# A change to a kernel

A Trainium2 kernel in Tile. Each change is traced through the code before it is run; then its result is given, and at the end why.

## The inputs

From the reference program:

~~~python
D_MODEL = 1024
BATCH = 1
SEQ = 512
DEPTH = 1
D_INNER = 2 * D_MODEL
D_ATTN = D_INNER // 2
D_SSM = D_INNER - D_ATTN
SB_HEAD_DIM = 64
SB_HEADS = D_ATTN // SB_HEAD_DIM
SSM_HEAD_DIM = 64
SSM_HEADS = D_SSM // SSM_HEAD_DIM
SSM_GROUPS = 2
SSM_STATE = 128
CONV_WIDTH = 4
SSD_CHUNK = 128
Q_BLOCK = 128
NORM_EPS = 1e-6
D_XBC = D_SSM + 2 * SSM_GROUPS * SSM_STATE
D_PROJ = 4 * D_ATTN + D_XBC + SSM_HEADS + D_SSM
DT_MIN = 1e-3
DT_MAX = 1e-1
CHUNK = 64
RET_HEADS = 4
RET_QK_DIM = 256
RET_V_DIM = 256
RET_QK = RET_HEADS * RET_QK_DIM
RET_V = RET_HEADS * RET_V_DIM
POOL_WINDOWS = (2, 4, 8, 16)
POOL_GROUPS = 4
POOL_GROUP_DIM = 256
POOL_WIDTH = POOL_GROUPS * POOL_GROUP_DIM
N_BRANCH = 2
IN_WIDTH = 2 * RET_QK + 2 * RET_V + POOL_WIDTH + N_BRANCH * D_MODEL
D_FF = 2816
ROPE_BASE = 10000.0
FFN_RES_WEIGHT = 0.5
_drawn_inputs = setup_inputs
def setup_inputs(seed=0):
    out = dict(first_inputs(seed))
    for name, value in second_inputs(seed + 1).items():
        if name != "x":
            out[name + "_2"] = value
    return out
def setup_inputs(seed=0):
    import zlib
    import numpy as np
    out = dict(_drawn_inputs(seed))
    spreads = {}
    factors = {'conv_b': 6.617,
     'd_skip': 3.422,
     'norm_ffn1_2': 5.904,
     'norm_mix_2': 3.879,
     'gate_bias_2': 8.0,
     'pool_scale_2': 19.307,
     'norm_ffn2_2': 34.146,
     'norm_final_2': 24.101}
    for name, (base, spread) in spreads.items():
        noise = np.random.default_rng([zlib.crc32(name.encode()), seed]).standard_normal(out[name].shape)
        drawn = base * np.exp(spread * noise) if base else spread * noise
        out[name] = jnp.asarray(drawn.astype(out[name].dtype))
    for name, factor in factors.items():
        out[name] = (out[name] * factor).astype(out[name].dtype)
    return out
~~~

## The kernel

This version passes the check below.

~~~python
import math
from collections import deque
from contextlib import ExitStack
import numpy as np
import concourse.bass as bass
import concourse.tile as tile
from concourse import mybir
F32 = mybir.dt.float32
F32R = mybir.dt.float32r
AF = mybir.ActivationFunctionType
ALU = mybir.AluOpType
PSUM = bass.MemoryType.PSUM
DRAM = bass.MemoryType.DRAM
P = 128
S = 512
D = 1024
KD = D // P
EPS = 1e-6
NEG = -1.0e30
FF = 2816
NF = FF // P
FH = NF // 2
ZC = (0, 346, 692, 1040)
SLOTS = (55, 16, 4)
WARM = (10, 18, 8, 5)
VEC = {}
def _vec_layout():
    n = 0
    for name, w in (
        ("gin", 8), ("bsh", 8), ("bsc", 8), ("bgt", 8), ("cw0", 12), ("cw1", 12), ("cw2", 12),
        ("cw3", 12), ("cb", 12), ("sbg", 8), ("ssg", 8), ("gf", 8), ("g1", 8), ("gm", 8), ("gb0", 8),
        ("gb1", 8), ("ps", 8), ("g2", 8), ("gfin", 8), ("dtb", 16), ("alog", 16), ("dsk", 16),
    ):
        VEC[name] = (n, w)
        n += w
    return n
NVEC = _vec_layout()
def program(tc, A, out, dump=None):
    nc = tc.nc
    PE, ACT, DVE, POOL, SP = nc.tensor, nc.scalar, nc.vector, nc.gpsimd, nc.sync
    es = ExitStack()
    cst = es.enter_context(tc.tile_pool(name="cst", bufs=1))
    sml = es.enter_context(tc.tile_pool(name="sml", bufs=2))
    act = es.enter_context(tc.tile_pool(name="act", bufs=A["_slots"][0]))
    wk = es.enter_context(tc.tile_pool(name="wk", bufs=A["_slots"][1]))
    wr = es.enter_context(tc.tile_pool(name="wr", bufs=4))
    wh = es.enter_context(tc.tile_pool(name="wh", bufs=3))
    wl = es.enter_context(tc.tile_pool(name="wl", bufs=3))
    pp = es.enter_context(tc.tile_pool(name="pp", bufs=8, space=PSUM))
    dr = es.enter_context(tc.tile_pool(name="dr", bufs=1, space=DRAM))
    es.enter_context(tc.manual_schedule(engines={mybir.EngineType.PE}))
    uid = [0]
    def nm(s):
        uid[0] += 1
        return f"{s}_{uid[0]}"
    def a(dt=F32, name="a", shape=(P, S)):
        return act.tile(list(shape), dt, tag="a", name=nm(name))
    def k_(dt=F32, name="k", shape=(P, S)):
        return wk.tile(list(shape), dt, tag="k", name=nm(name))
    def tbl(shape=(P, S)):
        return sml.tile(list(shape), F32, tag="tb", name=nm("tb"), bufs=A["_slots"][2])
    def small(shape, name, dt=F32, bufs=2):
        return sml.tile(list(shape), dt, tag=name, name=nm(name), bufs=bufs)
    def const(shape, name, dt=F32):
        return cst.tile(list(shape), dt, tag=name, name=name)
    def ps_(name="ps"):
        return pp.tile([P, S], F32, tag="p", name=nm(name))
    def after(later, earlier):
        tc.add_manual_dep(
            later.ins, earlier.ins.name,
            mybir.DependencyInfo(mybir.DependencyClass.Sync, mybir.DependencyReason.DATA), reason="order of loads")
    def mm(o, l, r, start, stop):
        PE.matmul(o, l, r, start=start, stop=stop)
    def mm3(o, w, x, start, stop):
        mm(o, w[0], x[0], start, False)
        mm(o, w[0], x[1], False, False)
        mm(o, w[1], x[0], False, stop)
    def cp(o, i, scale=None):
        if scale is None:
            ACT.copy(o, i)
        else:
            ACT.activation(o, i, AF.Copy, scale=scale)
    def lo(l, src, h, scale=None):
        if scale is None:
            return DVE.tensor_sub(l, src, h.bitcast(F32))
        return DVE.scalar_tensor_tensor(l, src, scale, h.bitcast(F32), op0=ALU.mult, op1=ALU.subtract)
    def split_into(h, l, src, scale=None):
        cp(h, src, scale)
        return lo(l, src, h, scale)
    def split(src, scale=None, name="s"):
        h, l = a(F32R, name + "h"), a(F32R, name + "l")
        split_into(h, l, src, scale)
        return h, l
    def wload(ap, n, dep=None, order=None):
        r = wr.tile([P, 1024], F32, tag="wr", name=nm("wr"))
        d = SP.dma_start(r[:, :n], ap)
        if dep is not None:
            after(d, dep)
        h = wh.tile([P, 1024], F32R, tag="wh", name=nm("wh"))
        l = wl.tile([P, 1024], F32R, tag="wl", name=nm("wl"))
        i = ACT.copy(h[:, :n], r[:, :n])
        j = DVE.tensor_sub(l[:, :n], r[:, :n], h[:, :n].bitcast(F32))
        if order is not None:
            after(i, order[0])
            after(j, order[1])
        return h, l
    class Stream:
        def __init__(self, ap, units):
            self.ap, self.units, self.i, self.cur = ap, units, 0, None
        def next(self):
            c, o = divmod(self.i, 8)
            if o == 0:
                n = 128 * min(8, self.units - self.i)
                self.cur = wload(self.ap[c, :, :n], n)
            self.i += 1
            return tuple(t[:, o * 128 : o * 128 + 128] for t in self.cur)
    queue = deque()
    def adv(n=10**9):
        while n > 0 and queue:
            try:
                n -= next(queue[0])
            except StopIteration:
                queue.popleft()
    def drain(job):
        while job in queue:
            adv(1)
    def put(job):
        queue.append(job)
        return job
    def proj(stream, xs, fin):
        ps = ps_("mp")
        for k, x in enumerate(xs):
            mm3(ps, stream.next(), x, k == 0, k == len(xs) - 1)
            yield 1
        fin(ps)
    def modeb(aps, n, xs, fin, side=None):
        pss = [ps_("mb") for _ in range(4)]
        for kk, ap in enumerate(aps):
            w = wload(ap, 2 * n)
            if side is not None:
                side(kk)
            for t in range(4):
                for k2 in range(2):
                    k = 2 * kk + k2
                    xh, xl = (x[:, t * P : (t + 1) * P] for x in xs[k])
                    h, l = (u[:, k2 * n : (k2 + 1) * n] for u in w)
                    o = pss[t][:, :n]
                    mm(o, xh, h, k == 0, False)
                    mm(o, xh, l, False, False)
                    mm(o, xl, h, False, k == KD - 1)
                if kk == len(aps) - 1:
                    fin(t, pss[t])
                yield 2
    crow = const([1, D], "crow")
    SP.dma_start(crow, A["c"])
    vec = const([P, NVEC], "vec")
    SP.dma_start(vec, A["vec"])
    cm = const([P, 320], "cm")
    SP.dma_start(cm, A["cm"])
    ident, triu = cm[:, 0:128], cm[:, 128:256]
    def V(name, j=None, w=1):
        b, n = VEC[name]
        return vec[:, b : b + n] if j is None else vec[:, b + j : b + j + w]
    ones = const([P, P], "ones")
    POOL.memset(ones, 1.0)
    mhalf = const([P, 4], "mhalf")
    POOL.memset(mhalf, -0.5)
    zcol = const([P, 1], "zcol")
    POOL.memset(zcol, 0.0)
    def colsum(sq, more=None, cols=range(4), pc=None):
        if pc is None:
            pc = ps_("pc")
        for j in cols:
            ts = [sq[:, j * P : (j + 1) * P]]
            if more is not None:
                ts.append(more[:, (j - cols[0]) * P : (j - cols[0] + 1) * P])
            for n, t in enumerate(ts):
                mm(pc[:, j : j + 1], t, ones[:, 0:1], n == 0, n == len(ts) - 1)
        return pc[:, 0:4]
    def rsq(src, inv_n, name="rc", dst=None):
        n = src.shape[1]
        t = small([P, 4], name + "t")[:, 0:n]
        DVE.tensor_scalar(t, src, inv_n, EPS, op0=ALU.mult, op1=ALU.add)
        r = small([P, 4], name)[:, 0:n] if dst is None else dst
        POOL.tensor_tensor(r, t, mhalf[:, 0:n], op=ALU.pow)
        return r
    def bcast(col, order=None):
        n = col.shape[1]
        dg = k_(F32, "dg")[:, : n * P]
        i = DVE.tensor_tensor(
            dg.rearrange("p (j t) -> p j t", j=n),
            ident.unsqueeze(1).to_broadcast([P, n, P]),
            col.unsqueeze(2).to_broadcast([P, n, P]), op=ALU.mult)
        if order is not None:
            after(i, order[0])
            after(order[1], i)
        pb = ps_("pb")[:, : n * P]
        mm(pb, ones, dg, True, True)
        return pb
    def sbuf(pb, name="rb", scale=None):
        r = a(F32, name)
        if scale is None:
            ACT.copy(r, pb)
        else:
            ACT.mul(r, pb, scale)
        return r
    def square(src, scale=None, name="sq"):
        t = k_(F32, name)
        if scale is None:
            ACT.activation(t, src, AF.Square)
        else:
            ACT.activation(t, src, AF.Square, scale=scale)
        return t
    def accum(acc, t, eng=DVE):
        if acc is None:
            return t
        n = k_(F32, "ssq")
        eng.tensor_add(n, acc, t)
        return n
    warm = ps_("warm")
    def warmup(n):
        for _ in range(n):
            mm(warm[:, 0:P], ones, ones, True, True)
    warmup(WARM[0])
    cact = const([P, D], "cact")
    silus = []
    for n in range(2):
        pb = ps_("pb")
        mm(pb, ones[0:1, :], crow[:, 512 * n : 512 * n + 512], True, True)
        silus.append(ACT.activation(cact[:, 512 * n : 512 * n + 512], pb, AF.Silu))
    bsc1 = const([P, 8], "bsc1")
    DVE.tensor_scalar(bsc1, V("bsc"), 1.0, None, op0=ALU.add)
    def matvec(src, col, dep=None):
        w = wr.tile([P, D], F32, tag="wr", name=nm("wa"))
        d = SP.dma_start(w, src)
        if dep is not None:
            after(d, dep)
        return DVE.scalar_tensor_tensor(w, w, 1.0, cact, op0=ALU.mult, op1=ALU.mult, accum_out=col)
    gs, sh, gate = const([P, 8], "gs"), const([P, 8], "sh"), const([P, 8], "gate")
    mv = const([P, 24], "mv")
    def modulation(k, dep=None, order=None):
        first = matvec(A["ada"][0, k], mv[:, k : k + 1], dep)
        if order is not None:
            after(first, order)
        second = matvec(A["ada"][1, k], mv[:, 8 + k : 9 + k], dep)
        DVE.tensor_add(sh[:, k : k + 1], mv[:, k : k + 1], V("bsh", k))
        DVE.scalar_tensor_tensor(gs[:, k : k + 1], mv[:, 8 + k : 9 + k], bsc1[:, k : k + 1], V("gin", k), op0=ALU.add, op1=ALU.mult)
        return first, second
    warmup(WARM[1])
    x0 = []
    sq = None
    for k in range(KD):
        t = a(F32, "x")
        SP.dma_start(t, A["xT"][k])
        x0.append(t)
        s = k_(F32, "sq")
        last = ACT.activation(s, t, AF.Square)
        if k in (2, 4):
            after(silus[k // 2 - 1], last)
        sq = accum(sq, s)
    pc = colsum(sq)
    warmup(WARM[2])
    rt = small([P, 4], "rct")
    order = DVE.tensor_scalar(rt, pc, 1.0 / D, EPS, op0=ALU.mult, op1=ALU.add)
    rc = small([P, 4], "rc")
    POOL.tensor_tensor(rc, rt, mhalf, op=ALU.pow)
    Rp = bcast(rc, modulation(0, order=order))
    Rb = sbuf(Rp)
    warmup(WARM[3])
    hx = []
    start_ps = [ps_("mp") for _ in range(6)]
    for k in range(KD):
        dep = last if k > 0 else None
        if k > 0:
            modulation(k, dep, order[1])
        h, l = a(F32R, "hxh"), a(F32R, "hxl")
        gk, sk = gs[:, k : k + 1], sh[:, k : k + 1]
        if k < 2:
            j = DVE.scalar_tensor_tensor(x0[k], x0[k], gk, Rp, op0=ALU.mult, op1=ALU.mult)
            i = ACT.activation(h, x0[k], AF.Identity, bias=sk)
            order = order if k else (i, j)
            DVE.scalar_tensor_tensor(l, x0[k], sk, h.bitcast(F32), op0=ALU.add, op1=ALU.subtract)
        else:
            POOL.tensor_tensor(x0[k], x0[k], Rb, op=ALU.mult)
            ACT.activation(x0[k], x0[k], AF.Identity, bias=sk, scale=gk)
            split_into(h, l, x0[k])
        hx.append((h, l))
        w = wload(A["wst"][k], 768, dep, order if k else None)
        for n, (i, j) in enumerate(((0, 0), (1, 0), (0, 1))):
            for m in range(6):
                mm(start_ps[m], w[i][:, m * P : (m + 1) * P], hx[k][j], k == 0 and n == 0, k == KD - 1 and n == 2)
    xbc = []
    def conv(ps, m):
        t = a(F32, "xbc")
        ACT.activation(t, ps, AF.Identity, bias=V("cb", m), scale=V("cw3", m))
        for s in (1, 2, 3):
            DVE.scalar_tensor_tensor(t[:, s:], ps[:, : S - s], V(f"cw{3 - s}", m), t[:, s:], op0=ALU.mult, op1=ALU.add)
        ACT.activation(t, t, AF.Silu)
        xbc.append(t)
    for m in range(6):
        conv(start_ps[m], m)
    st = Stream(A["wxbc"], 48)
    for m in range(6, 12):
        put(proj(st, hx, lambda ps, m=m: conv(ps, m)))
    zs = [[a(F32, "zs") for _ in range(2)] for _ in range(4)]
    xdtb = const([P, 4, 16], "xdtb")
    def z_part(s):
        c0, c1 = ZC[s], ZC[s + 1]
        def fin(t, ps):
            if s == 0:
                DVE.tensor_add(xdtb[:, t, :], ps[:, 0:16], V("dtb"))
            for half in range(2):
                b, e = max(c0 - 16, 512 * half, 0), min(c1 - 16, 512 * half + 512)
                if b < e:
                    ACT.activation(zs[t][half][:, b - 512 * half : e - 512 * half], ps[:, b + 16 - c0 : e + 16 - c0], AF.Silu)
        return put(modeb([A[f"wz{s}"][k] for k in range(4)], c1 - c0, hx, fin))
    zjobs = [z_part(s) for s in range(3)]
    VS = [[None] * 4 for _ in range(4)]
    def gate_part(m):
        matvec(A["ada"][2, m], mv[:, 16 + m : 17 + m])
        if m == 7:
            DVE.tensor_add(gate, mv[:, 16:24], V("bgt"))
    def v_part(half):
        def fin(t, ps):
            for u in range(2):
                vt = a(F32R, "VS", (P, 4, P))
                src = ps[:, 256 * u : 256 * u + 256].rearrange("p (h d) -> p h d", h=4)
                split_into(vt[:, :, 0:64], vt[:, :, 64:128], src)
                VS[t][2 * half + u] = vt
        return put(modeb([A["wv"][half, k] for k in range(4)], 512, hx, fin, lambda kk: gate_part(4 * half + kk)))
    vjobs = [v_part(half) for half in range(2)]
    adv(56)
    xtok = []
    for c in range(4):
        xtok.append([])
        for half in range(2):
            pt = ps_("pt")
            for i in range(4):
                PE.transpose(pt[:, i * P : (i + 1) * P], xbc[4 * half + i][:, c * P : (c + 1) * P], ident)
            t = a(F32, "xtok")
            ACT.copy(t, pt)
            xtok[c].append(t)
            adv(2)
    drain(zjobs[0])
    nA = const([P, 16], "nA")
    after(ACT.activation(nA, V("alog"), AF.Exp), last)
    xf = xdtb.rearrange("p c h -> p (c h)")
    e = const([P, 64], "sp_e")
    DVE.scalar_tensor_tensor(e, xf, -1.0, xf, op0=ALU.mult, op1=ALU.min)
    ACT.activation(e, e, AF.Exp)
    q = const([P, 64], "sp_q")
    DVE.tensor_scalar(q, e, 2.0, None, op0=ALU.add)
    DVE.reciprocal(q, q)
    DVE.tensor_mul(e, e, q)
    e2 = const([P, 64], "sp_e2")
    DVE.tensor_mul(e2, e, e)
    DVE.tensor_scalar(q, e2, 1.0 / 15, None, op0=ALU.mult)
    for n in (13, 11, 9, 7, 5, 3):
        DVE.scalar_tensor_tensor(q, q, 1.0 / n, e2, op0=ALU.add, op1=ALU.mult)
    DVE.scalar_tensor_tensor(q, q, 1.0, e, op0=ALU.add, op1=ALU.mult)
    dt = const([P, 4, 16], "dt")
    dtf = dt.rearrange("p c h -> p (c h)")
    DVE.tensor_scalar(dtf, xf, 0.0, None, op0=ALU.max)
    DVE.scalar_tensor_tensor(dtf, q, 2.0, dtf, op0=ALU.mult, op1=ALU.add)
    ld = const([P, 4, 16], "ld")
    DVE.scalar_tensor_tensor(ld, dt, -1.0, nA.unsqueeze(1).to_broadcast([P, 4, 16]), op0=ALU.mult, op1=ALU.mult)
    ldf = ld.rearrange("p c h -> p (c h)")
    adv(10)
    pr = ps_("pr")
    mm(pr[0:64, 0:P], ldf, triu, True, True)
    acr = const([64, P], "acr")
    ACT.copy(acr, pr[0:64, 0:P])
    acd = dr.tile([64, P], F32, tag="acd", name="acd")
    SP.dma_start(acd, acr)
    pa = ps_("pa")
    mm(pa[:, 0:64], triu, ldf, True, True)
    ac = const([P, 64], "ac")
    ACT.copy(ac, pa[:, 0:64])
    nac = const([P, 64], "nac")
    DVE.tensor_scalar(nac, ac, -1.0, None, op0=ALU.mult)
    eac = const([P, 64], "eac")
    ACT.activation(eac, ac, AF.Exp)
    BT, CT = xbc[8:10], xbc[10:12]
    ssum = const([P, 8], "ssum")
    sst = const([P, 8], "sst")
    ssr = const([P, 4], "ssr")
    def h8(ap):
        return ap.rearrange("p (h q) -> p h q", h=8)
    def b8(col):
        return col.unsqueeze(2).to_broadcast([P, 8, 64])
    pend = []
    def post():
        for c in pend:
            for g in range(2):
                y = xtok[c][g]
                DVE.tensor_mul(y, y, zs[c][g])
                s = k_(F32, "sq")
                ACT.activation(s, y, AF.Square, accum_out=ssum[:, 2 * c + g : 2 * c + g + 1])
            DVE.tensor_add(sst[:, c : c + 1], ssum[:, 2 * c : 2 * c + 1], ssum[:, 2 * c + 1 : 2 * c + 2])
            DVE.tensor_scalar(sst[:, 4 + c : 5 + c], sst[:, c : c + 1], 1.0 / D, EPS, op0=ALU.mult, op1=ALU.add)
            POOL.tensor_tensor(ssr[:, c : c + 1], sst[:, 4 + c : 5 + c], mhalf[:, 0:1], op=ALU.pow)
            for g in range(2):
                ACT.mul(xtok[c][g], xtok[c][g], ssr[:, c : c + 1])
        pend.clear()
    prev = None
    for c in range(4):
        ck = slice(c * P, (c + 1) * P)
        rb = []
        for hq in range(4):
            t = tbl((P, 4, P))
            r0 = c * 16 + hq * 4
            SP.dma_start(t, acd[r0 : r0 + 4, :].unsqueeze(0).to_broadcast([P, 4, P]))
            rb.append(t)
        tot = small([P, 16], "tot")
        for hq in range(4):
            DVE.tensor_copy(tot[:, 4 * hq : 4 * hq + 4], rb[hq][:, :, P - 1 : P].rearrange("p h o -> p (h o)"))
        acc = ac[:, c * 16 : c * 16 + 16]
        pcb = ps_("pcb")
        for g in range(2):
            mm(pcb[:, g * P : (g + 1) * P], BT[g][:, ck], CT[g][:, ck], True, True)
        if c < 3:
            for g in range(2):
                PE.transpose(pcb[:, 256 + g * P : 256 + (g + 1) * P], BT[g][:, ck], ident)
        cbt = k_(F32, "cbt")
        ACT.copy(cbt, pcb) if c < 3 else ACT.copy(cbt[:, 0:256], pcb[:, 0:256])
        cbs, btm = cbt[:, 0:256], cbt[:, 256:512]
        if c < 3:
            dend = small([P, 16], "dend")
            DVE.tensor_sub(dend, tot, acc)
            ACT.activation(dend, dend, AF.Exp)
            cdec = small([P, 16], "cdec")
            ACT.activation(cdec, tot, AF.Exp)
        xdt, xt = [], []
        for g in range(2):
            hs = slice(8 * g, 8 * g + 8)
            t = k_(F32, "xdt")
            DVE.tensor_tensor(h8(t), h8(xtok[c][g]), b8(dt[:, c, hs]), op=ALU.mult)
            xdt.append(t)
            POOL.tensor_tensor(h8(xtok[c][g]), h8(xtok[c][g]), b8(V("dsk")[:, hs]), op=ALU.mult)
            if c < 3:
                t = k_(F32, "xt")
                DVE.tensor_tensor(h8(t), h8(xdt[g]), b8(dend[:, hs]), op=ALU.mult)
                xt.append(t)
        for hq in range(4):
            t = rb[hq]
            POOL.affine_select(t, t, pattern=[[0, 4], [1, P]], compare_op=ALU.is_ge, fill=NEG, base=0, channel_multiplier=-1)
            for h in range(4):
                hc = c * 16 + 4 * hq + h
                ACT.activation(t[:, h, :], t[:, h, :], AF.Exp, bias=nac[:, hc : hc + 1])
            g = hq // 2
            DVE.tensor_tensor(t, t, cbs[:, g * P : (g + 1) * P].unsqueeze(1).to_broadcast([P, 4, P]), op=ALU.mult)
        adv(4)
        if c > 0:
            for g in range(2):
                po = ps_("po")
                mm(po, CT[g][:, ck], prev[g], True, True)
                t = k_(F32, "yo")
                DVE.tensor_tensor(h8(t), h8(po), b8(eac[:, c * 16 + 8 * g : c * 16 + 8 * g + 8]), op=ALU.mult)
                DVE.tensor_add(xtok[c][g], xtok[c][g], t)
        adv(4)
        if c < 3:
            new = []
            for g in range(2):
                pst = ps_("pst")
                mm(pst, btm[:, g * P : (g + 1) * P], xt[g], True, True)
                t = a(F32, "prev")
                if c == 0:
                    ACT.copy(t, pst)
                else:
                    DVE.tensor_tensor(h8(t), h8(prev[g]), b8(cdec[:, 8 * g : 8 * g + 8]), op=ALU.mult)
                    DVE.tensor_add(t, t, pst)
                new.append(t)
            prev = new
        adv(6)
        for g in range(2):
            y = xtok[c][g]
            yp = ps_("yp")
            for h in range(8):
                hh = 8 * g + h
                mm(yp[:, h * 64 : h * 64 + 64], rb[hh // 4][:, hh % 4, :], xdt[g][:, h * 64 : h * 64 + 64], True, True)
            DVE.tensor_add(y, y, yp)
            adv(4)
        pend.append(c)
        if zjobs[2] not in queue:
            post()
    drain(zjobs[2])
    post()
    adv(6)
    ys = []
    for i in range(8):
        pt = ps_("pty")
        for c in range(4):
            PE.transpose(pt[:, c * P : (c + 1) * P], xtok[c][i // 4][:, (i % 4) * P : (i % 4 + 1) * P], ident)
        ys.append((a(F32R, "ysh"), a(F32R, "ysl")))
        ys_done = split_into(*ys[i], pt, V("ssg", i))
        adv(3)
    adv()
    if dump is not None:
        dump("ys", [t[0] for t in ys])
    so1 = Stream(A["wo1s"], 64)
    half1 = [dr.tile([P, S], F32, tag=f"x1_{m}", name=f"x1_{m}") for m in range(8)]
    def ssm_out(ps, m):
        xr = tbl()
        SP.dma_start(xr, A["xT"][m])
        DVE.scalar_tensor_tensor(xr, ps, gate[:, m : m + 1], xr, op0=ALU.mult, op1=ALU.add)
        SP.dma_start(half1[m], xr)
    for m in range(8):
        put(proj(so1, ys, lambda ps, m=m: ssm_out(ps, m)))
    sq_, sk_, sz_ = Stream(A["wq"], 64), Stream(A["wk"], 64), Stream(A["wza"], 64)
    QS, KH, KL, os_, szs = {}, {}, {}, {}, {}
    def q_fin(ps, j):
        for e in range(2):
            own, oth = slice(64 * e, 64 * e + 64), slice(64 - 64 * e, 128 - 64 * e)
            t = a(F32R, "QS")
            ACT.mul(t[own], ps[own], 0.125)
            lo(t[oth], ps[own], t[own], 0.125)
            QS[2 * j + e] = t
    def k_fin(ps, j):
        for e in range(2):
            own, oth = slice(64 * e, 64 * e + 64), slice(64 - 64 * e, 128 - 64 * e)
            t, u = a(F32R, "KH"), a(F32R, "KL")
            ACT.copy(t[own], ps[own])
            ACT.copy(t[oth], ps[own])
            lo(u[own], ps[own], t[own])
            lo(u[oth], ps[own], t[own])
            KH[2 * j + e], KL[2 * j + e] = t, u
    def z_fin(ps, j):
        sz = a(F32, "sz")
        ACT.activation(sz, ps, AF.Sigmoid)
        DVE.tensor_mul(sz, sz, ps)
        szs[j] = sz
        gated(j)
    def gated(j):
        if j in szs and j in os_ and os_[j][1] == 2:
            DVE.tensor_mul(szs[j], szs[j], os_[j][0])
    kjobs = []
    for j in range(8):
        put(proj(sq_, hx, lambda ps, j=j: q_fin(ps, j)))
        kjobs.append(put(proj(sk_, hx, lambda ps, j=j: k_fin(ps, j))))
        if j >= 2:
            put(proj(sz_, hx, lambda ps, j=j - 2: z_fin(ps, j)))
    for j in (6, 7):
        zlast = put(proj(sz_, hx, lambda ps, j=j: z_fin(ps, j)))
    osq = None
    W = {}
    def scores(i):
        w = {}
        for bank in ([(3, 0)], [(2, 0), (0, 384)], [(1, 0)]):
            z = ps_("z")
            end = 0
            for qb, off in bank:
                n = (qb + 1) * P
                zz = z[:, off : off + n]
                end = off + n
                qs = QS[i][:, qb * P : qb * P + P]
                mm(zz, qs, KH[i][:, 0:n], True, False)
                mm(zz, qs, KL[i][:, 0:n], False, True)
            om, be = k_(F32, "om"), k_(F32, "be")
            ACT.activation(om[:, :end], z[:, :end], AF.Sigmoid, scale=-1.0)
            ACT.activation(be[:, :end], z[:, :end], AF.Sigmoid)
            for qb, off in bank:
                n = (qb + 1) * P
                for t, fill in ((om, 1.0), (be, 0.0)):
                    d = t[:, off + n - P : off + n]
                    POOL.affine_select(d, d, pattern=[[-1, P]], compare_op=ALU.is_gt, fill=fill, base=0, channel_multiplier=1)
                o = om[:, off : off + n][:, ::-1]
                DVE.tensor_tensor_scan(o, o, zcol.to_broadcast([P, n]), 1.0, op0=ALU.mult, op1=ALU.add)
                DVE.tensor_tensor(be[:, off : off + n - 1], be[:, off : off + n - 1], om[:, off + 1 : off + n], op=ALU.mult)
                w[qb] = be[:, off : off + n]
        W[i] = w
    def transposed(i):
        w, wT = W[i], {}
        for bank in ([(0, 0)], [(1, 0), (3, 384)], [(2, 0)]):
            pt = ps_("pw")
            end = 0
            for kb, off in bank:
                for qb in range(3, kb - 1, -1):
                    cc = off + (qb - kb) * P
                    PE.transpose(pt[:, cc : cc + P], w[qb][:, kb * P : kb * P + P], ident)
                    end = max(end, cc + P)
            th, tl = k_(F32R, "wTh"), k_(F32R, "wTl")
            split_into(th[:, :end], tl[:, :end], pt[:, :end])
            for kb, off in bank:
                n = (4 - kb) * P
                wT[kb] = (th[:, off : off + n], tl[:, off : off + n])
        W[i] = wT
    def mix_values(i):
        nonlocal osq
        j, e = divmod(i, 2)
        po = ps_("po")
        for kb in range(4):
            v = VS[kb][i // 4][:, i % 4, :]
            mm(po[:, kb * P : S], v, W[i][kb][0], kb == 0, False)
            mm(po[:, kb * P : S], v, W[i][kb][1], False, kb == 3)
        if e == 0:
            os_[j] = [a(F32, "o"), 0]
        o = os_[j][0]
        tmp = k_(F32, "tmp")
        ACT.copy(tmp[0:64], po[64:128])
        DVE.tensor_add(o[64 * e : 64 * e + 64], po[0:64], tmp[0:64])
        os_[j][1] += 1
        if e == 1:
            osq = accum(osq, square(o), POOL if j < 6 else DVE)
            gated(j)
    for i in range(16):
        drain(kjobs[i // 2])
        scores(i)
        adv(4)
        if i > 0:
            mix_values(i - 1)
        adv(4)
        transposed(i)
        adv(3)
    adv()
    so2 = Stream(A["wo1a"], 64)
    ya = [split(szs[j], V("sbg", j), name="ya") for j in range(7)]
    pss = [ps_("mp") for _ in range(3)]
    keep = []
    Ra = None
    gc1 = const([P, 8], "gc1")
    DVE.tensor_mul(gc1, V("gf"), V("g1"))
    s1 = s2 = None
    res, xs = [], []
    def attn_out(ps, m):
        nonlocal s1, s2
        xr = tbl()
        SP.dma_start(xr, half1[m])
        t = k_(F32, "t")
        DVE.tensor_mul(t, ps, Ra)
        r = a(F32, "res")
        DVE.scalar_tensor_tensor(r, t, gate[:, m : m + 1], xr, op0=ALU.mult, op1=ALU.add)
        res.append(r)
        eng = DVE if m >= 6 else POOL
        xs.append(split(r, gc1[:, m : m + 1], name="xs"))
        s1 = accum(s1, square(r), eng)
        s2 = accum(s2, square(r, V("gf", m)), eng)
    for m in range(3):
        for k in range(7):
            mm3(pss[m], so2.next(), ya[k], k == 0, False)
            if m == 0 and k == 1:
                mix_values(15)
                ya.append(split(szs[7], V("sbg", 7), name="ya"))
        keep.append(so2.next())
        if m == 1:
            pc = colsum(osq)
        if m >= 1:
            mm3(pss[m - 1], keep[m - 1], ya[7], False, True)
    mm3(pss[2], keep[2], ya[7], False, True)
    Ra = sbuf(bcast(rsq(pc, 1.0 / D)))
    for m in range(3):
        attn_out(pss[m], m)
    for m in range(3, 8):
        put(proj(so2, ya, lambda ps, m=m: attn_out(ps, m)))
    adv()
    if dump is not None:
        dump("y1", res)
    ff = {}
    def ffn(xs, win, wout, norm, gnext, last=False):
        si, so = Stream(win, 2 * NF * 8), Stream(wout, NF * 8)
        nxt = []
        ff["prev"], ff["ssq"] = ff.get("ssq"), None
        for half in range(2):
            aa = []
            for f in range(FH):
                pg, pu = ps_("mp"), ps_("mp")
                for n, ps in enumerate((pg, pu)):
                    for k in range(KD):
                        mm3(ps, si.next(), xs[k], k == 0, k == KD - 1)
                        if half == 0 and f == 0 and (n, k) in ((0, 6), (1, 6)):
                            norm(n)
                g = k_(F32, "g")
                DVE.tensor_mul(g, pg, ff["Rb"])
                ACT.activation(g, g, AF.Silu)
                DVE.tensor_mul(g, g, pu)
                aa.append(split(g, name="aa"))
            for m in range(8):
                if last and half == 1 and m == 7:
                    return aa, so
                ps = ps_("mp")
                for k in range(FH):
                    mm3(ps, so.next(), aa[k], k == 0, k == FH - 1)
                t = k_(F32, "t")
                DVE.tensor_mul(t, ps, ff["Rh"])
                DVE.tensor_add(res[m], res[m], t)
                if half == 1:
                    if gnext is not None:
                        nxt.append(split(res[m], V(gnext, m), name="xs"))
                    ff["ssq"] = accum(ff["ssq"], square(res[m]), DVE if m >= 6 else POOL)
        return nxt
    def norm1(n):
        if n == 0:
            ff["p1"], ff["p2"] = colsum(s1), colsum(s2)
            return
        R1 = rsq(ff["p1"], 1.0 / D, "R1")
        rr = small([P, 4], "rr")
        DVE.tensor_mul(rr, R1, R1)
        v2 = small([P, 4], "v2")
        DVE.tensor_mul(v2, ff["p2"], rr)
        R2 = rsq(v2, 1.0 / D, "R2")
        Rt = small([P, 4], "Rt")
        DVE.tensor_mul(Rt, R1, R2)
        pb = bcast(Rt)
        ff["Rb"], ff["Rh"] = sbuf(pb), sbuf(pb, scale=0.5)
        R1b = bcast(R1)
        for m in range(8):
            DVE.scalar_tensor_tensor(res[m], res[m], V("gf", m), R1b, op0=ALU.mult, op1=ALU.mult)
    def norm2(n):
        if n == 0:
            ff["p1"] = colsum(ff["prev"])
            return
        pb = bcast(rsq(ff["p1"], 1.0 / D))
        ff["Rb"], ff["Rh"] = sbuf(pb), sbuf(pb, scale=0.5)
    us = ffn(xs, A["f1i"], A["f1o"], norm1, "gm")
    spill = []
    for m in range(8):
        d = dr.tile([P, S], F32, tag=f"h1_{m}", name=f"h1_{m}")
        SP.dma_start(d, res[m])
        spill.append(d)
    if dump is not None:
        dump("h1", res)
    Rc = const([P, 4], "Rc")
    sqk = Stream(A["w2qk"], 128)
    vts, sgs, qts, kts, rgs = {}, {}, {}, {}, {}
    def v2_part(hp):
        vts[hp], sgs[hp] = [], []
        def fin_v(t, ps):
            vts[hp].append(split(ps, Rc[:, t : t + 1], name="v2"))
        def fin_g(t, ps):
            g = a(F32, "sg")
            ACT.activation(g, ps, AF.Silu, scale=Rc[:, t : t + 1])
            sgs[hp].append(g)
        put(modeb([A["w2v"][hp, k] for k in range(4)], 512, us, fin_v))
        put(modeb([A["w2g"][hp, k] for k in range(4)], 512, us, fin_g))
    def qk_part(h, d):
        hold = []
        def fin(ps):
            hold.append(ps)
            if len(hold) == 2:
                p1, p2 = hold
                t = [k_(F32, "ro") for _ in range(4)]
                DVE.tensor_mul(t[0], p1, cosR)
                DVE.tensor_mul(t[2], p1, sinR)
                DVE.tensor_mul(t[1], p2, sinR)
                DVE.tensor_mul(t[3], p2, cosR)
                DVE.tensor_sub(t[0], t[0], t[1])
                DVE.tensor_add(t[2], t[2], t[3])
                d[h] = [split(t[0], name="rt"), split(t[2], name="rt")]
        put(proj(sqk, us, fin))
        return put(proj(sqk, us, fin))
    ready = {}
    for hp in range(2):
        v2_part(hp)
        for h in (2 * hp, 2 * hp + 1):
            qk_part(h, qts)
            ready[h] = qk_part(h, kts)
    adv(6)
    pc = colsum(ff["ssq"])
    rsq(pc, 1.0 / D, dst=Rc)
    adv(8)
    pb = bcast(Rc)
    Rb = sbuf(pb, "Rb2")
    cosR, sinR = a(F32, "cosR"), a(F32, "sinR")
    for t, n in ((cosR, 0), (sinR, 1)):
        tt = tbl()
        SP.dma_start(tt, A["rot"][n])
        DVE.tensor_mul(t, tt, Rb)
    def ret_scores(h):
        qt, kt = qts[h], kts[h]
        Dt = tbl()
        SP.dma_start(Dt, A["dec"][h])
        sc = {}
        for bank in ([(0, 0)], [(1, 0), (3, 384)], [(2, 0)]):
            ps = ps_("sc")
            f, th, tl = k_(F32, "scf"), k_(F32R, "sch"), k_(F32R, "scl")
            end = 0
            for kb, off in bank:
                n = (4 - kb) * P
                o = ps[:, off : off + n]
                for d in range(2):
                    mm3(o, tuple(u[:, kb * P : kb * P + P] for u in kt[d]), tuple(u[:, kb * P : S] for u in qt[d]), d == 0, d == 1)
                DVE.tensor_mul(f[:, off : off + n], o, Dt[:, 0:n])
                end = off + n
            split_into(th[:, :end], tl[:, :end], f[:, :end])
            for kb, off in bank:
                sc[kb] = (th, tl, off)
            adv(2)
        return sc
    def ret_values(h, sc):
        vt, sg = vts[h // 2], sgs[h // 2]
        rs = small([P, 4], "rs")
        pos = []
        for half in range(2):
            po = ps_("ro")
            pos.append(po)
            for tb2 in range(2):
                tb = 2 * half + tb2
                o = po[:, 256 * tb2 : 256 * tb2 + 256]
                for kb in range(tb + 1):
                    th, tl, off = sc[kb]
                    cc = off + (tb - kb) * P
                    vh, vl = (u[:, 256 * (h % 2) : 256 * (h % 2) + 256] for u in vt[kb])
                    mm(o, th[:, cc : cc + P], vh, kb == 0, False)
                    mm(o, th[:, cc : cc + P], vl, False, False)
                    mm(o, tl[:, cc : cc + P], vh, False, kb == tb)
                s = k_(F32, "sq")
                ACT.activation(s[:, 0:256], o, AF.Square, accum_out=rs[:, tb : tb + 1])
            adv(3)
        rc = rsq(rs, 1.0 / 256, "rcr")
        rg = []
        for half in range(2):
            t = a(F32, "rg")
            for tb2 in range(2):
                tb = 2 * half + tb2
                DVE.scalar_tensor_tensor(
                    t[:, 256 * tb2 : 256 * tb2 + 256], pos[half][:, 256 * tb2 : 256 * tb2 + 256], rc[:, tb : tb + 1],
                    sg[tb][:, 256 * (h % 2) : 256 * (h % 2) + 256], op0=ALU.mult, op1=ALU.mult)
            rg.append(t)
        rgs[h] = rg
    sp = Stream(A["w2p"], 64)
    pds = [[] for _ in range(4)]
    def pool_fin(ps, g):
        p = k_(F32, "p")
        DVE.tensor_mul(p, ps, Rb)
        cur, step = p, 1
        for _ in range(g + 1):
            n = k_(F32, "pw")
            DVE.tensor_add(n[:, step:], cur[:, step:], cur[:, : S - step])
            POOL.tensor_copy(n[:, 0:step], cur[:, 0:step])
            cur, step = n, step * 2
        POOL.tensor_tensor(cur[:, 0:16], cur[:, 0:16], cm[:, 256 + 16 * g : 272 + 16 * g], op=ALU.mult)
        d = k_(F32, "pd")
        DVE.scalar_tensor_tensor(d, cur, 1.0 / 2 ** (g + 1), p, op0=ALU.mult, op1=ALU.subtract)
        pds[g].append(split(d, name="pd"))
    for m in range(8):
        put(proj(sp, us, lambda ps, m=m: pool_fin(ps, m // 2)))
    for h in range(4):
        drain(ready[h])
        adv(6)
        sc = ret_scores(h)
        adv(5)
        ret_values(h, sc)
    adv(8)
    rets = []
    for h in range(4):
        for i in range(2):
            pt = ps_("rt")
            for tb in range(4):
                c0 = 256 * (tb % 2) + i * P
                PE.transpose(pt[:, tb * P : (tb + 1) * P], rgs[h][tb // 2][:, c0 : c0 + P], ident)
            rets.append(split(pt, name="ret"))
            adv(2)
    adv()
    if dump is not None:
        dump("rets", [t[0] for t in rets])
    sg0, sg1 = Stream(A["w2g0"], 64), Stream(A["w2g1"], 64)
    sru, spu, so_ = Stream(A["wru"], 64), Stream(A["wpu"], 64), Stream(A["w2o"], 64)
    pw = Stream(A["pw"], 16)
    mg, mh, pol = [], [], []
    def gate_fin(ps, name, m, dst):
        g = a(F32, "mg")
        DVE.tensor_mul(g, ps, Rb)
        ACT.activation(g, g, AF.Sigmoid, bias=V(name, m))
        dst.append(g)
    def ret_fin(ps, m):
        DVE.tensor_mul(mg[m], mg[m], ps)
    g1s = []
    def pol_fin(ps, m):
        g = g1s[m]
        DVE.tensor_mul(g, g, ps)
        DVE.tensor_add(g, g, mg[m])
        mh.append(split(g, name="mh"))
    for m in range(8):
        put(proj(sg0, us, lambda ps, m=m: gate_fin(ps, "gb0", m, mg)))
        put(proj(sru, rets, lambda ps, m=m: ret_fin(ps, m)))
    adv()
    for g in range(4):
        for i in range(2):
            put(proj(pw, pds[g], lambda ps, n=2 * g + i: pol.append(split(ps, V("ps", n), name="pol"))))
    adv()
    if dump is not None:
        dump("pol", [t[0] for t in pol])
    for m in range(8):
        put(proj(sg1, us, lambda ps, m=m: gate_fin(ps, "gb1", m, g1s)))
        put(proj(spu, pol, lambda ps, m=m: pol_fin(ps, m)))
    adv()
    xs = []
    ff["ssq"] = None
    def mix_out(ps, m):
        hr = tbl()
        SP.dma_start(hr, spill[m])
        res[m] = a(F32, "res")
        DVE.tensor_add(res[m], hr, ps)
        xs.append(split(res[m], V("g2", m), name="xs"))
        ff["ssq"] = accum(ff["ssq"], square(res[m]), DVE if m >= 6 else POOL)
    for m in range(8):
        put(proj(so_, mh, lambda ps, m=m: mix_out(ps, m)))
    adv()
    if dump is not None:
        dump("h2", res)
    aa, so = ffn(xs, A["f2i"], A["f2o"], norm2, None, last=True)
    w = [so.next() for _ in range(FH)]
    ssq7 = ff["ssq"]
    for m in range(7):
        ACT.mul(res[m], res[m], V("gfin", m))
    HS = S // 2
    pend = None
    for hf in range(3):
        if hf < 2:
            c = slice(hf * HS, hf * HS + HS)
            ps = ps_("mp")
            for k in range(FH):
                mm3(ps[:, 0:HS], w[k], tuple(u[:, c] for u in aa[k]), k == 0, k == FH - 1)
                if k == 8 and pend is not None:
                    pend()
            t = k_(F32, "t")
            DVE.tensor_mul(t[:, 0:HS], ps[:, 0:HS], ff["Rh"][:, c])
            DVE.tensor_add(res[7][:, c], res[7][:, c], t[:, 0:HS])
            s = k_(F32, "sq")
            ACT.activation(s[:, 0:HS], res[7][:, c], AF.Square)
            ACT.mul(res[7][:, c], res[7][:, c], V("gfin", 7))
            def finish(hf=hf, c=c, s=s):
                cols = (2 * hf, 2 * hf + 1)
                pc = colsum(ssq7, s, cols)
                pb = bcast(rsq(pc[:, 2 * hf : 2 * hf + 2], 1.0 / D))
                rb = k_(F32, "rbf")
                ACT.copy(rb[:, 0:HS], pb)
                for m2 in range(4):
                    t = k_(F32, "out", (P, 2, HS))
                    for u in range(2):
                        m = 2 * m2 + u
                        if m2 == 3:
                            POOL.tensor_tensor(t[:, u, :], res[m][:, c], rb[:, 0:HS], op=ALU.mult)
                        else:
                            DVE.tensor_tensor(t[:, u, :], res[m][:, c], pb, op=ALU.mult)
                    SP.dma_start(out[hf, m2], t)
            pend = finish
    pend()
    es.close()
def _units(w, halves=1):
    k, m = w.shape[0] // P, w.shape[1] // P
    b = w.reshape(halves, k // halves, P, m, P).transpose(0, 3, 1, 2, 4).reshape(-1, P, P)
    return _chunks(b)
def _chunks(b):
    n = -(-len(b) // 8) * 8
    if n != len(b):
        b = np.concatenate([b, np.zeros((n - len(b), P, P), b.dtype)])
    return np.ascontiguousarray(b.reshape(n // 8, 8, P, P).transpose(0, 2, 1, 3)).reshape(n // 8, P, 8 * P)
def _pairs(w):
    n = w.shape[1]
    return np.ascontiguousarray(w.reshape(4, 2, P, n).transpose(0, 2, 1, 3)).reshape(4, P, 2 * n)
def _tables():
    f = np.float32
    cm = np.zeros((P, 320), f)
    cm[:, 0:128] = np.eye(P)
    cm[:, 128:256] = np.triu(np.ones((P, P)))
    t = np.arange(16)
    for g in range(4):
        w = 2 ** (g + 1)
        cm[:, 256 + 16 * g : 272 + 16 * g] = (w / np.minimum(t + 1.0, w)).astype(f)
    inv = (f(10000.0) ** (-np.arange(128, dtype=f) / f(128))).astype(f)
    ang = np.arange(S, dtype=f)[None, :] * inv[:, None]
    rot = np.stack([np.cos(ang), np.sin(ang)]).astype(f)
    s, tt = np.arange(P)[:, None], np.arange(S)[None, :]
    keep = (tt // 64) >= (s // 64)
    dec = np.stack([
        np.where(keep, np.exp(np.log(1.0 - 2.0 ** (-5.0 - h)) * np.abs(tt - s)), 0.0) / 16.0 for h in range(4)
    ]).astype(f)
    return cm, rot, dec
def prepare(i):
    i = {k: np.asarray(v) for k, v in i.items()}
    o = {}
    o["xT"] = np.ascontiguousarray(i["x"][0].T).reshape(KD, P, S)
    def col(v):
        return v.reshape(-1, P).T
    def rep(v):
        return np.broadcast_to(v.reshape(1, -1), (P, v.size))
    b = i["b_ada"][0]
    cw = i["conv_w"][0]
    parts = {
        "gin": col(i["norm_in_gain"][0]), "bsh": col(b[0:D]), "bsc": col(b[D : 2 * D]),
        "bgt": col(b[2 * D :]), "cw0": col(cw[0]), "cw1": col(cw[1]), "cw2": col(cw[2]), "cw3": col(cw[3]),
        "cb": col(i["conv_b"][0]), "sbg": col(i["sb_norm_gain"][0]), "ssg": col(i["ssm_norm_gain"][0]),
        "gf": col(i["norm_f_gain"]), "g1": col(i["norm_ffn1_2"][0]), "gm": col(i["norm_mix_2"][0]),
        "gb0": col(i["gate_bias_2"][0, 0]), "gb1": col(i["gate_bias_2"][0, 1]), "ps": col(i["pool_scale_2"][0]),
        "g2": col(i["norm_ffn2_2"][0]), "gfin": col(i["norm_final_2"]), "dtb": rep(i["dt_bias"][0]),
        "alog": rep(i["a_log"][0]), "dsk": rep(i["d_skip"][0]),
    }
    o["vec"] = np.ascontiguousarray(np.concatenate([parts[n] for n in VEC], axis=1))
    o["cm"], o["rot"], o["dec"] = _tables()
    o["c"] = np.ascontiguousarray(i["c"])
    o["ada"] = np.ascontiguousarray(i["w_ada"][0].T).reshape(3, 8, P, D)
    w = i["w_in"][0]
    o["wq"], o["wk"], o["wza"] = (_units(w[:, n * D : (n + 1) * D]) for n in (0, 1, 3))
    o["wv"] = np.stack([_pairs(w[:, 2 * D + 512 * n : 2 * D + 512 * n + 512]) for n in range(2)])
    x0 = 4 * D
    o["wst"] = np.ascontiguousarray(w[:, x0 : x0 + 768]).reshape(8, P, 768)
    o["wxbc"] = _units(w[:, x0 + 768 : x0 + 1536])
    zd = w[:, x0 + 1536 :]
    for n in range(3):
        o[f"wz{n}"] = _pairs(zd[:, ZC[n] : ZC[n + 1]])
    wo = i["w_out"][0]
    o["wo1a"], o["wo1s"] = _units(wo[:D]), _units(wo[D:])
    def ffi(w):
        w = w.reshape(8, P, 2, NF, P).transpose(3, 2, 0, 1, 4)
        return _chunks(np.ascontiguousarray(w).reshape(-1, P, P))
    o["f1i"], o["f2i"] = ffi(i["ffn1_w_in_2"][0]), ffi(i["ffn2_w_in_2"][0])
    o["f1o"], o["f2o"] = _units(i["ffn1_w_out_2"][0], 2), _units(i["ffn2_w_out_2"][0], 2)
    w = i["w_in_2"][0]
    qk = w[:, : 2 * D].reshape(8, P, 2, 4, 2, P).transpose(3, 2, 4, 0, 1, 5)
    o["w2qk"] = _chunks(np.ascontiguousarray(qk).reshape(-1, P, P))
    o["w2v"] = np.stack([_pairs(w[:, 2 * D + 512 * n : 2 * D + 512 * n + 512]) for n in range(2)])
    o["w2g"] = np.stack([_pairs(w[:, 3 * D + 512 * n : 3 * D + 512 * n + 512]) for n in range(2)])
    o["w2p"], o["w2g0"], o["w2g1"] = (_units(w[:, n * D : (n + 1) * D]) for n in (4, 5, 6))
    pw = i["pool_w_2"][0].reshape(4, 2, P, 2, P).transpose(0, 3, 1, 2, 4)
    o["pw"] = _chunks(np.ascontiguousarray(pw).reshape(-1, P, P))
    o["wru"], o["wpu"], o["w2o"] = _units(i["w_ret_up_2"][0]), _units(i["w_pool_up_2"][0]), _units(i["w_out_2"][0])
    return o
def gather(y):
    return np.ascontiguousarray(y.transpose(0, 4, 1, 3, 2)).reshape(1, S, D)
def kernel(**inputs):
    import concourse.bacc as bacc
    from concourse.bass_utils import run_bass_kernel_spmd
    nc = bacc.Bacc("TRN2", target_bir_lowering=False, num_devices=1)
    arrays, A = {}, {"_slots": SLOTS}
    for name, v in prepare(inputs).items():
        arrays[f"in_{name}"] = v
        A[name] = nc.dram_tensor(f"in_{name}", v.shape, mybir.dt.from_np(v.dtype), kind="ExternalInput").ap()
    out = nc.dram_tensor("out_T", (2, 4, P, 2, S // 2), F32, kind="ExternalOutput").ap()
    with tile.TileContext(nc) as tc:
        program(tc, A, out)
    r = run_bass_kernel_spmd(nc, [arrays], core_ids=[0])
    return gather(np.asarray(r.results[0]["out_T"]))
~~~

## The check

Each version is built for the chip and then run in the instruction-level simulator with its race detector on. The run must end, and the outputs must be finite and agree with the reference within bounds. A version can fail by a data race, a semaphore race, a deadlock, NaN or inf, wrong values, a read of memory that it has not written, or a refusal by the build. The simulator fills memory that was never written with NaN and refuses most reads of bytes that still belong to an earlier tile. Tile gives a tile its slot at its first write; tiles of one tag take their slots in the order in which the code first writes them, while other ready work may be reordered; a deadlock over slots is found when the kernel is built.

## Change 1, to the kernel above

~~~diff
--- before.py
+++ after.py
@@ -22,7 +22,7 @@
 FH = NF // 2
 ZC = (0, 346, 692, 1040)
 SLOTS = (55, 16, 4)
-WARM = (10, 18, 8, 5)
+WARM = (24, 26, 8, 5)
 VEC = {}
 def _vec_layout():
     n = 0
@@ -151,12 +151,9 @@
                 if kk == len(aps) - 1:
                     fin(t, pss[t])
                 yield 2
+    vec = const([P, NVEC], "vec")
+    cm = const([P, 320], "cm")
     crow = const([1, D], "crow")
-    SP.dma_start(crow, A["c"])
-    vec = const([P, NVEC], "vec")
-    SP.dma_start(vec, A["vec"])
-    cm = const([P, 320], "cm")
-    SP.dma_start(cm, A["cm"])
     ident, triu = cm[:, 0:128], cm[:, 128:256]
     def V(name, j=None, w=1):
         b, n = VEC[name]
@@ -221,6 +218,8 @@
     def warmup(n):
         for _ in range(n):
             mm(warm[:, 0:P], ones, ones, True, True)
+    scr = const([P, 1], "scr")
+    ACT.activation(scr, zcol, AF.Silu)
     warmup(WARM[0])
     cact = const([P, D], "cact")
     silus = []
@@ -229,7 +228,6 @@
         mm(pb, ones[0:1, :], crow[:, 512 * n : 512 * n + 512], True, True)
         silus.append(ACT.activation(cact[:, 512 * n : 512 * n + 512], pb, AF.Silu))
     bsc1 = const([P, 8], "bsc1")
-    DVE.tensor_scalar(bsc1, V("bsc"), 1.0, None, op0=ALU.add)
     def matvec(src, col, dep=None):
         w = wr.tile([P, D], F32, tag="wr", name=nm("wa"))
         d = SP.dma_start(w, src)
@@ -253,11 +251,16 @@
         t = a(F32, "x")
         SP.dma_start(t, A["xT"][k])
         x0.append(t)
+        if k == 1:
+            SP.dma_start(crow, A["c"])
         s = k_(F32, "sq")
         last = ACT.activation(s, t, AF.Square)
-        if k in (2, 4):
-            after(silus[k // 2 - 1], last)
+        if k in (4, 5):
+            after(silus[k - 4], last)
         sq = accum(sq, s)
+    SP.dma_start(vec, A["vec"])
+    SP.dma_start(cm, A["cm"])
+    DVE.tensor_scalar(bsc1, V("bsc"), 1.0, None, op0=ALU.add)
     pc = colsum(sq)
     warmup(WARM[2])
     rt = small([P, 4], "rct")
@@ -285,7 +288,7 @@
             ACT.activation(x0[k], x0[k], AF.Identity, bias=sk, scale=gk)
             split_into(h, l, x0[k])
         hx.append((h, l))
-        w = wload(A["wst"][k], 768, dep, order if k else None)
+        w = wload(A["wst"][k], 768, dep, order)
         for n, (i, j) in enumerate(((0, 0), (1, 0), (0, 1))):
             for m in range(6):
                 mm(start_ps[m], w[i][:, m * P : (m + 1) * P], hx[k][j], k == 0 and n == 0, k == KD - 1 and n == 2)
~~~

### Trace

1. The hunks in order.
- `WARM` goes from (10, 18, 8, 5) to (24, 26, 8, 5): more PE matmuls into the `warm` bank.
- `vec`, `cm`, `crow`: the tiles are still named at the same place, but the three loads `SP.dma_start(crow, A["c"])`, `SP.dma_start(vec, A["vec"])` and `SP.dma_start(cm, A["cm"])` leave it.
- New `scr` [128, 1] in `cst`, written by an ACT Silu that reads `zcol`.
- `DVE.tensor_scalar(bsc1, ...)` leaves its place after the `silus` loop.
- In the `x0` loop, the `crow` load is issued at k == 1. The manual edges on `silus` move from k in (2, 4) to k in (4, 5).
- After that loop come the `vec` load, the `cm` load and the `bsc1` instruction.
- `wload(A["wst"][k], 768, dep, order)` now passes `order` at k = 0 too.

2. `WARM`. `warmup(n)` issues n times `mm(warm[:, 0:P], ones, ones, True, True)`. Each is a closed group of 128 fp32 columns in the first of the eight `pp` banks. `warm` holds no value that anything reads, and `ones` is set by `POOL.memset(ones, 1.0)` above. The counts become 24, 26, 8 and 5; no index depends on them. PE follows code order because of `manual_schedule`. This closes.

3. `scr`. Who writes `zcol` before the Silu reads it? `POOL.memset(zcol, 0.0)` stands after `mhalf`, well above `warmup`, so the traced read has a writer and Tile adds the POOL to ACT wait. The output is [128, 1] fp32 in SBUF, with input and output both 128 partitions. Nothing reads `scr`. The operand is legal on ScalarE, and growth is 4 bytes of row before padding. This closes.

4. `vec`. Every read goes through `V(...)`. The first in code order was `V("bsc")`. That instruction now stands after `SP.dma_start(vec, A["vec"])`. The next reads are `V("bsh", k)` and `V("gin", k)` in `modulation`, called first at `Rp = bcast(rc, modulation(0, order=order))`, which is later. `bsc1` is written before `modulation(0)` reads `bsc1[:, k : k + 1]`. Definitions of `V` and `modulation` only build slices when called. This closes.

5. `cm`. `ident, triu = cm[:, 0:128], cm[:, 128:256]` takes views and reads no bytes. The first access is `ident.unsqueeze(1)` inside `bcast(rc, ...)`, after the `cm` load. This closes in the same way.

6. `order` at k = 0. Before the branch `order` is an instruction, not a tuple, so is `order[0]` valid in `wload`? At k = 0 the branch k < 2 runs `order = order if k else (i, j)`, so `order` is the pair by the time `wload` is called. In `wload`, `after(i, order[0])` puts the ACT copy of the weights behind the ACT Identity of `x0[0]`, and `after(j, order[1])` puts the DVE subtraction behind the DVE multiplication. Does that close a cycle? The pair needs `gs`, `sh` and `Rp`, which need `modulation(0)`, `cact` and the `x` squares; none of these needs `w` of k = 0. The `wr` tag has 4 slots: 0a, 0b, wst0, 1a, then 1b takes 0a's slot, which `matvec` frees without needing wst0. No cycle appears.

7. The `silus` edges. `after(silus[k - 4], last)` with k = 4 gives index 0 behind the Square of x4, and k = 5 gives index 1 behind the Square of x5. Both indices exist, and the Squares depend only on `x` loads and `k_` slots (16). `sq` tiles are consumed by `accum` on DVE. The two `pb` banks stay held until the Silus finish; `warm`, `pb`, `pb` and `pc` make four of eight banks, and the Silus do not need `pc`. No deadlock is found from the edges alone.

8. `crow`. Who writes these bytes before the first read? The first reads are in the `silus` loop: `mm(pb, ones[0:1, :], crow[:, 512 * n : 512 * n + 512], True, True)` for n = 0 (columns 0 to 511) and n = 1 (columns 512 to 1023). That loop was not moved: it stands between `warmup(WARM[0])` and the definition of `matvec`, as context lines around the removed `bsc1` show.

9. The only write of `crow` is now `if k == 1: SP.dma_start(crow, A["c"])` inside `for k in range(KD)`, which follows the `silus` loop and `warmup(WARM[1])`. Hand run in code order: `crow` named; 24 warm matmuls; mm n = 0 reads `crow`; Silu 0; mm n = 1 reads `crow`; Silu 1; 26 warm matmuls; load x0; load x1; load `crow`. Both reads precede the write.

10. Could the dependency tracking still order the load ahead of the matmuls? Dependencies follow the order in which the code makes accesses. A read with no earlier writer gets no wait on data; the later load gets a write-after-read edge on the two matmuls, so it is held behind them. PE keeps code order under `manual_schedule`, so the matmuls cannot move past later PE work either. The manual edges delay the Silus, which come after the matmuls; they give the matmuls no wait on the load. Placing the load at k == 1 among the DMAs suits an order in which the row arrives third, but nothing printed makes the matmuls wait for it.

11. Consequence. `crow` is a `cst` tile with one slot, given at its first write; at the traced read it has had no write. The bytes are unwritten memory, filled with NaN. If the read were let through, `pb`, then `cact`, then every `matvec` column would carry NaN. A builder that makes the read wait for the slot would find a circle with the write-after-read edge. The plain fault comes first: a read of bytes that nobody has written.

12. Weighing. The moves of `vec`, `cm` and `bsc1`, the `scr` activation and the `order` argument close on the lines quoted. The `crow` read ahead of its only load holds on every schedule, because the traced order fixes it. The forecast is a failure as a read of never-written memory. A build-time deadlock over the unplaced slot is the next possibility, and NaN after that.

Verdict before the run: it reads memory that it has not written, or goes out of bounds (chance of passing: 4 in 100).

### Result

The version read memory that it had not written, or went out of bounds.

~~~text
RuntimeError: Attempt to read data for sbuf tensor crow_85 (id: 8) accessed memory that's uninitialized
~~~

## Trying a fix

Step 9 of the trace found this fault: the message's `crow_85` is the `crow` tile, whose reads in the `silus` loop precede its only load. The repair must put those reads behind the load while keeping the load third, after x0 and x1.

~~~diff
--- before.py
+++ after.py
@@ -224,8 +224,4 @@
     cact = const([P, D], "cact")
     silus = []
-    for n in range(2):
-        pb = ps_("pb")
-        mm(pb, ones[0:1, :], crow[:, 512 * n : 512 * n + 512], True, True)
-        silus.append(ACT.activation(cact[:, 512 * n : 512 * n + 512], pb, AF.Silu))
     bsc1 = const([P, 8], "bsc1")
     def matvec(src, col, dep=None):
@@ -245,5 +241,4 @@
         DVE.scalar_tensor_tensor(gs[:, k : k + 1], mv[:, 8 + k : 9 + k], bsc1[:, k : k + 1], V("gin", k), op0=ALU.add, op1=ALU.mult)
         return first, second
-    warmup(WARM[1])
     x0 = []
     sq = None
@@ -254,4 +249,9 @@
         if k == 1:
             SP.dma_start(crow, A["c"])
+            for n in range(2):
+                pb = ps_("pb")
+                mm(pb, ones[0:1, :], crow[:, 512 * n : 512 * n + 512], True, True)
+                silus.append(ACT.activation(cact[:, 512 * n : 512 * n + 512], pb, AF.Silu))
+            warmup(WARM[1])
         s = k_(F32, "sq")
         last = ACT.activation(s, t, AF.Square)
~~~

The load now precedes both `crow` matmuls, so they wait for it. The PE order and the PSUM tile order stay as they were, since the `x0` loop held no PE work. `silus` has both entries before k = 4. The Squares need at most 15 of 16 `wk` slots, eight `sq` and seven sums, so the edges close no circle. The remaining risk is a second fault in the start-up order that the first one hid. Chance of passing: 90 in 100.

The patched version passed the check.

The run confirms that both `crow` matmuls may stand directly behind the load at k == 1; the patched version was not run on a chip. The patch cures the fault: with the reads behind the load in the code, Tile adds the missing data wait. It keeps every part of the change. Loading x0, x1 and `crow` above the old `silus` loop would be another place to mend. Moving `warmup(WARM[1])` along keeps the PE order, but no run tested it alone.

## Why change 1 failed

Tile draws dependencies in the order in which the code makes accesses: a read with no earlier writer gets no wait for data, and a later load can only be ordered behind it. The rule comes from the code order and Tile's access tracking; the message agrees with it and names the tile. Before the change, `SP.dma_start(crow, A["c"])` stood directly after the tile was named, above every read.

A chip would be harmed: with no wait on the load, the matmuls would take whatever SBUF held, and `cact`, hence every modulation column, could be wrong. This follows from the code's order; it was not run on a chip.

The trace in hindsight. The forecast was right. Step 9 decided it, and step 10 showed that no wait could come from elsewhere.

Recounted: `WARM` 24 and 26 match the calls; the indices `silus[k - 4]` give 0 and 1; columns 0 to 511 and 512 to 1023 cover the row; `warm`, two `pb` and `pc` are four of eight banks.

Step 11's alternative, a circle over the slot at build, rested on a guess about the builder; the result settles it, since the program was built and stopped at the read. Steps 4, 5, 6 and 7 hold: the patched version leaves the `vec` and `cm` loads, `bsc1`, the `order` argument and the edges on `silus` as the change set them, and it passed.

To carry over. When a load is moved down past other code in a Tile kernel, find every traced read that is meant to take the loaded bytes and check that it still stands after the load, since a read placed before the only write gets no wait for it.
